# A change to a kernel

A Trainium2 kernel in Tile. Each change is traced through the code before it is run; then its result is given, and at the end why.

## The inputs

From the reference program:

~~~python
D_MODEL = 1024
BATCH = 1
SEQ = 1024
DEPTH = 1
GRID_W = 64
N_HEADS = 8
N_KV_HEADS = 2
HEAD_DIM = 64
ROPE_THETA = 10000.0
Q_BLOCK = 128
SSD_D_INNER = 1024
SSD_HEAD_DIM = 64
SSD_N_HEADS = SSD_D_INNER // SSD_HEAD_DIM
SSD_GROUPS = 2
SSD_HEADS_PER_GROUP = SSD_N_HEADS // SSD_GROUPS
SSD_D_STATE = 128
SSD_CONV_W = 5
SSD_CHUNK = 128
PEER_HEADS = 8
PEER_N_KEYS = 128
PEER_N_EXPERTS = PEER_N_KEYS * PEER_N_KEYS
PEER_D_QUERY = 256
PEER_D_HALF = PEER_D_QUERY // 2
PEER_TOPK = 16
PEER_TOKEN_BLOCK = 128
N_BRANCH = 2
EPS = 1e-6
ATT_Q_W = N_HEADS * HEAD_DIM
ATT_KV_W = N_KV_HEADS * HEAD_DIM
SSD_XBC_W = SSD_D_INNER + 2 * SSD_GROUPS * SSD_D_STATE
GATE_W = N_BRANCH * D_MODEL
IN_W = ATT_Q_W + 2 * ATT_KV_W + SSD_D_INNER + SSD_XBC_W + 2 * SSD_N_HEADS + GATE_W
kernel_name = 'hybrid_gqa_ssd_peer_encoder_block'
~~~

The reference program's inputs, by name, type and shape:

~~~text
x: float32 [1, 1024, 1024]
c: float32 [1, 1024]
ada_w: float32 [1, 1024, 6144]
ada_b: float32 [1, 6144]
norm1_w: float32 [1, 1024]
w_in: float32 [1, 1024, 5408]
q_gain: float32 [1, 64]
k_gain: float32 [1, 64]
conv_w: float32 [1, 5, 1536]
conv_b: float32 [1, 1536]
dt_bias_f: float32 [1, 16]
dt_bias_b: float32 [1, 16]
a_log_f: float32 [1, 16]
a_log_b: float32 [1, 16]
d_skip: float32 [1, 16]
ssd_norm_w: float32 [1, 1024]
w_attn_up: float32 [1, 512, 1024]
w_ssd_up: float32 [1, 1024, 1024]
w_out: float32 [1, 1024, 1024]
norm2_w: float32 [1, 1024]
peer_w_query: float32 [1, 1024, 2048]
peer_keys1: float32 [1, 8, 128, 128]
peer_keys2: float32 [1, 8, 128, 128]
peer_u: float32 [1, 16384, 1024]
peer_v: float32 [1, 16384, 1024]
final_norm_w: float32 [1024]
~~~

## The kernel

This version passes the check below. Parts that the changes do not touch are left out, as marked.

~~~python
from collections import deque
from contextlib import ExitStack
import numpy as np
import concourse.bass as bass
import concourse.tile as tile
from concourse import mybir
from concourse._compat import with_exitstack
F32 = mybir.dt.float32
FR = mybir.dt.float32r
BF = mybir.dt.bfloat16
I32 = mybir.dt.int32
U32 = mybir.dt.uint32
AF = mybir.ActivationFunctionType
OP = mybir.AluOpType
AX = mybir.AxisListType
PSUM = bass.MemoryType.PSUM
D = 1024
S = 1024
TB = 384
NT = S // 128
NB = -(-TB // 128)
TA = S - TB
TQ = NB * 128
NJ = -(-TA // 512)
W2 = TA // NJ
CUTS = [(0, TQ)] + [(TQ + j * W2, W2) for j in range(NJ)]
EPS = 1e-6
NEG = -3.0e38
EG = 3
NPARK = 72
BSTEP = 3
FSTEP = 2
NROW = 9
VG = 4
ROUTE = 2.3
QPOOL = 2
RSTEPS = 18
LEAD = 0.0
GTB = 1
PB = 7
NGA = 4
GB = 6
RDVE = 1
HOLD = 8
NAT = 8
DGET = 1.6
DLOAD = 1.6
WR = 3
NW = 1
KEEP = 4
SB = 3
NSTG = 2
WH = 2
WL = 2
VB = 3
M0 = 2
TBLK = max(w for w in range(4, 65, 4) if TA % w == 0)
C_ADAB, C_N1, C_N2, C_FN, C_SN, C_CW, C_CB, C_DS, C_QG, C_KG = 0, 48, 56, 64, 72, 80, 140, 152, 160, 161
N_COLS = 162
K_ID, K_SEL, K_ONE, K_FOLD, N_KA = 0, 128, 640, 768, 832
K_BSEL, K_QSEL, N_KN, K_HSEL, K_U, K_L, K_GT, K_LT, N_KB = 0, 32, 544, 544, 1568, 1696, 1824, 1952, 2080
K_IO, K_I50, N_KR = 0, 128, 178
PARKED = [c for c in range(128) if (c + 1) * NPARK // 128 > c * NPARK // 128]
PAIRS = [(a, b) for a in range(16) for b in range(16) if (a + 1) * (b + 1) <= 16]
LENS = [16 // (a + 1) for a in range(16)]
STARTS = [sum(LENS[:a]) for a in range(16)]
NCAND = len(PAIRS)
# ... lines 68 to 87 left out
    kr = np.zeros((128, N_KR), np.float32)
# ... lines 89 to 91 left out
def rope_tables():
    inv = (np.float32(10000.0) ** (-np.arange(0, 32, 2, dtype=np.float32) / np.float32(32))).astype(np.float32)
    t = np.arange(S)
    row, col = (t // 64).astype(np.float32), (t % 64).astype(np.float32)
    tab = np.zeros((2, 128, S), np.float32)
    for p in range(128):
        d = p % 64
        ang = (row if d < 32 else col) * inv[d % 16]
        tab[0, p] = np.cos(ang)
        tab[1, p] = np.sin(ang) * (-1.0 if d % 32 < 16 else 1.0)
    return tab
@with_exitstack
def block(ctx, tc, A, out, dbg=None):
    nc = tc.nc
    dbg = dbg or {}
    V, ACT, PE, POOL = nc.vector, nc.scalar, nc.tensor, nc.gpsimd
    RSPLIT = [None, (V, POOL), (V, V)][RDVE]
    def dump(name, i, ap):
        if name in dbg:
            nc.sync.dma_start(dbg[name][i], ap)
    def pool(name, side="left", space=None):
        kw = {"space": space} if space is not None else {"side": side}
        return tc.alloc_tile_pool(name=name, bufs=1, reuse_waits="tile", **kw)
    dram = ctx.enter_context(tc.tile_pool(name="dram", bufs=1, space=bass.MemoryType.DRAM))
    const = ctx.enter_context(tc.tile_pool(name="const", bufs=1))
    ka = const.tile([128, N_KA], F32, name="ka")
    nc.sync.dma_start(ka, A["ka"])
    cols = const.tile([128, N_COLS], F32, name="cols")
    nc.sync.dma_start(cols, A["cols"])
    rows = const.tile([128, 64], F32, name="rows")
    nc.sync.dma_start(rows, A["rows"].to_broadcast([128, 64]))
    mod = const.tile([128, 48], F32, name="mod")
    A1 = const.tile([128, 8], F32, name="A1")
    A2 = const.tile([128, 8], F32, name="A2")
    ident = ka[:, K_ID:K_ID + 128]
    one = ka[:, K_ONE:K_ONE + 128]
    def scratch(shape, name):
        return dram.tile(shape, F32, name=name)
# ... lines 130 to 139 left out
    def manual(*engines):
        m = tc.manual_schedule(engines={getattr(mybir.EngineType, e) for e in engines})
        m.__enter__()
        return lambda: m.__exit__(None, None, None)
    def f32(t):
        return t.bitcast(F32)
    def v2(ap):
        return ap.rearrange("p (s w) -> p s w", s=2)
    def split(src, hi, lo, eng=None):
        ACT.copy(hi, src)
        (eng or POOL).tensor_tensor(lo, src, f32(hi), op=OP.subtract)
    wp = pool("wp")
    def weights(src, kd, eng=None):
        hi = wp.tile([128, 8, 128], FR, name="wh", bufs=WH)
        lo = wp.tile([128, 8, 128], FR, name="wl", bufs=WL)
        for k in range(0, kd, 4):
            raw = wp.tile([128, 4, 128], F32, name="wr", bufs=WR)
            nc.sync.dma_start(raw, src[:, k:k + 4])
            split(raw, hi[:, k:k + 4], lo[:, k:k + 4], eng and eng[k // 4])
        return hi, lo
    def mm3(o, w, x, first, last):
        (wh, wl), (xh, xl) = w, x
        PE.matmul(o, lhsT=wh, rhs=xh, start=first, stop=False)
        PE.matmul(o, lhsT=wh, rhs=xl, start=False, stop=False)
        PE.matmul(o, lhsT=wl, rhs=xh, start=False, stop=last)
    def sums(sq, acc, n, first, last, sel=None):
        q = n // 4
        for i in range(4):
            PE.matmul(acc[32 * i:32 * i + 32, :q], lhsT=one[:, 0:32] if sel is None else sel,
                      rhs=sq[:, i * q:(i + 1) * q], start=first, stop=last)
    def rstd(p, acc, n, scale, bufs=1):
        q = n // 4
        t, r, w = (p.tile([128, q], F32, name=f"rstd{i}_{q}", bufs=bufs) for i in range(3))
        V.tensor_scalar(t, acc[:, :q], scale, EPS, op0=OP.mult, op1=OP.add)
        ACT.activation(r, t, AF.Sqrt)
        V.reciprocal(r, r)
        for _ in range(2):
            V.tensor_tensor(w, r, r, op=OP.mult)
            V.scalar_tensor_tensor(w, w, -0.5, t, op0=OP.mult, op1=OP.mult)
            V.scalar_tensor_tensor(r, w, 1.5, r, op0=OP.add, op1=OP.mult)
        return r
    def rbcast(o, rs, n, sel=None):
        q = n // 4
        w = n if n <= 512 else n // 2
        for i in range(4):
            s, at = divmod(i * q, w)
            dst = o[:, s, at:at + q] if n > 512 else o[:, at:at + q]
            PE.matmul(dst, lhsT=(ka[:, K_SEL + 128 * i:K_SEL + 128 * (i + 1)] if sel is None else sel[:, 128 * i:128 * (i + 1)]),
                      rhs=rs, start=True, stop=True, skip_group_check=True)
        return o if n > 512 else o[:, :n]
    psA = pool("psA", space=PSUM)
    def P2():
        return psA.tile([128, 2, 512], F32, name="pa", bufs=3)
    def P1():
        return psA.tile([128, 512], F32, name="pb", bufs=2)
    hp = pool("hp", "right")
    hh = hp.tile([128, 8, S], FR, name="hh")
    hl = hp.tile([128, 8, S], FR, name="hl")
    p0 = pool("p0")
    def ada(i0, i1, new, cs):
        for i in range(i0, i1):
            at = new()
            nc.sync.dma_start(at, A["adaT"][i])
            V.scalar_tensor_tensor(at, at, 1.0, cs, op0=OP.mult, op1=OP.mult, accum_out=mod[:, i:i + 1])
        V.tensor_add(mod[:, i0:i1], mod[:, i0:i1], cols[:, C_ADAB + i0:C_ADAB + i1])
    def condition(cs):
        nc.sync.dma_start(cs, A["cv"].to_broadcast([128, D]))
        ACT.activation(cs, cs, AF.Silu)
        return cs
    def at_tile():
        return p0.tile([128, D], F32, name="at", bufs=NAT)
    done = manual("DVE", "Pool", "Activation")
    cs = condition(p0.tile([128, D], F32, name="cs"))
    def shift_scale(m):
        ada(m, m + 1, at_tile, cs)
        ada(8 + m, 9 + m, at_tile, cs)
        V.scalar_tensor_tensor(A1[:, m:m + 1], mod[:, 8 + m:9 + m], 1.0, cols[:, C_N1 + m:C_N1 + m + 1], op0=OP.add, op1=OP.mult)
    for m in range(2):
        shift_scale(m)
    xt = p0.tile([128, 8, S], F32, name="xt")
    for m in range(8):
        nc.sync.dma_start(xt[:, m], A["xT"][:, m])
    FIRST = (4, 0, 1)
    acc = P1()
    for m in range(8):
        sq = p0.tile([128, S], F32, name="sq", bufs=2)
        ACT.activation(sq, xt[:, m], AF.Square)
        sums(sq, acc, S, m == 0, m == 7)
    raws = [p0.tile([128, 8, 128], F32, name="w3r", bufs=2) for _ in range(2)]
# ... lines 229 to 232 left out
    for raw in raws:
        W3.append([p0.tile([128, 8, 128], FR, name=n, bufs=2) for n in ("w3h", "w3l")])
        split(raw, *W3[-1])
    rb = p0.tile([128, S], F32, name="rb")
# ... lines 237 to 244 left out
        for (wh, wl), o in zip(W3, O3):
# ... lines 246 to 252 left out
    def w_in(m, dest):
        wh, wl = weights(A["wi"][m], 8)
        for j in range(2):
            o = dest(j)
            for kd in range(8):
                js = slice(j * 512, (j + 1) * 512)
                mm3(o, (wh[:, kd], wl[:, kd]), (hh[:, kd, js], hl[:, kd, js]), kd == 0, kd == 7)
            yield j, o
    pq = pool("pq", "right")
    qs = [pq.tile([128, S], FR, name=f"qs{h}") for h in range(8)]
    kh = [pq.tile([128, S], FR, name=f"kh{h}") for h in range(2)]
    kl = [pq.tile([128, S], FR, name=f"kl{h}") for h in range(2)]
    vs = pq.tile([128, 8, 2, 2, 64], FR, name="vs")
    pr = pool("pr")
    kb = pr.tile([128, N_KN], F32, name="kb")
    nc.sync.dma_start(kb, A["kb"][:, :N_KN])
    cos = pr.tile([128, S], F32, name="cos")
    sin = pr.tile([128, S], F32, name="sin")
    nc.sync.dma_start(cos, A["rope"][0])
    nc.sync.dma_start(sin, A["rope"][1])
    def raw_tile(m):
        raw = pr.tile([128, S], F32, name="raw", bufs=5)
        o = P2()
        for j, oj in w_in(m, lambda j: o[:, j]):
            ACT.copy(raw[:, j * 512:(j + 1) * 512], oj)
        return raw
    def norms(m, raw):
        sq = pr.tile([128, S], F32, name="sq")
        ACT.activation(sq, raw, AF.Square)
        acc = P1()
        sums(sq, acc, S, True, True, kb[:, K_BSEL:K_BSEL + 32])
        return m, raw, rstd(pr, acc, S, 1.0 / 64, 3)
    def values_of(raw):
        o = P2()
        for b in range(8):
            PE.transpose(o[:, b // 4, (b % 4) * 128:(b % 4 + 1) * 128], raw[:, b * 128:(b + 1) * 128], ident)
        ov = o.rearrange("p s (b k d) -> p (s b) k d", b=4, k=2)
        ACT.copy(vs[:, :, :, 0, :], ov)
        V.tensor_tensor(vs[:, :, :, 1, :], ov, f32(vs)[:, :, :, 0, :], op=OP.subtract)
    def heads(m, raw, r):
        rb = rbcast(P2(), r, S, kb[:, K_QSEL:K_QSEL + 512])
        g = cols[:, C_KG:C_KG + 1] if m == 4 else cols[:, C_QG:C_QG + 1]
        V.scalar_tensor_tensor(v2(raw), v2(raw), g, rb, op0=OP.mult, op1=OP.mult)
        sw = pr.tile([128, S], F32, name="sw")
        V.stream_shuffle(sw, raw, list(range(16, 32)) + list(range(16)))
        POOL.tensor_tensor(raw, raw, cos, op=OP.mult)
        V.tensor_tensor(sw, sw, sin, op=OP.mult)
        V.tensor_tensor(raw, raw, sw, op=OP.add)
# ... lines 301 to 316 left out
    for m, o in zip(FIRST, O3):
        raw = pr.tile([128, S], F32, name="raw", bufs=5)
# ... lines 319 to 337 left out
    dr = drp.tile([32, S], F32, name="dr")
    pc = pool("pc")
    half = pc.tile([128, 12], F32, name="half")
    V.tensor_scalar(half, cols[:, C_CB:C_CB + 12], 0.5, None, op0=OP.mult)
    def conv_tiles():
        for m in (8, 9, 10, 11, 12, 0, 1, 2, 3, 4, 5, 6, 7):
            if m == 12:
                for j, o in w_in(18, lambda j: psB.tile([128, 512], F32, name="w", bufs=1)):
# ... lines 346 to 348 left out
            pad = pc.tile([128, S + 4], F32, name="pad")
            POOL.memset(pad[:, 0:2], 0.0)
            POOL.memset(pad[:, S + 2:S + 4], 0.0)
            for j, o in w_in(6 + m, lambda j: psB.tile([128, 512], F32, name="w", bufs=1)):
                ACT.copy(pad[:, 2 + j * 512:2 + (j + 1) * 512], o)
            cv = pc.tile([128, S], F32, name="cv", bufs=2)
# ... lines 355 to 360 left out
            th = pc.tile([128, S], F32, name="th")
# ... lines 362 to 366 left out
    def probabilities(g, qb):
        for r in range(4):
            h = 4 * g + r
            o = psB.tile([128, 2, 512], F32, name="s", bufs=2)
# ... lines 371 to 374 left out
            st = pt.tile([128, 4], F32, name="st", bufs=6)
            V.tensor_reduce(st[:, 0:1], o, axis=AX.XY, op=OP.max)
            V.tensor_scalar(st[:, 1:2], st[:, 0:1], -0.125, None, op0=OP.mult)
            p = pt.tile([128, S], F32, name="p", bufs=PB)
# ... lines 379 to 382 left out
    def values(g, qb, P):
        oo = psB.tile([128, 512], F32, name="oo")
        def halves_of(sb):
            tp = psB.tile([128, 512], F32, name="tp", bufs=2)
            for r in range(4):
                PE.transpose(tp[:, r * 128:(r + 1) * 128], P[r][:, sb * 128:(sb + 1) * 128], ident)
            th = pt.tile([128, 512], FR, name="th", bufs=2)
            tl = pt.tile([128, 512], FR, name="tl", bufs=2)
            split(tp, th, tl, V)
            return th, tl
# ... lines 393 to 399 left out
        low = pt.tile([64, 512], F32, name="low")
        ACT.copy(low, oo[64:128, :])
        at = pt.tile([128, 2, 128], F32, name="at")
# ... lines 403 to 406 left out
    def gate_tiles():
        for m in range(24 - NGA, 24):
            t = pc.tile([128, S], F32, name="cv", bufs=2)
            for j, o in w_in(19 + m, lambda j: psB.tile([128, 512], F32, name="w", bufs=1)):
                ACT.copy(t[:, j * 512:(j + 1) * 512], o)
            nc.sync.dma_start(g_d[m - 8], t)
            yield
    def columns():
        yield from conv_tiles()
        yield from gate_tiles()
    conv = columns()
    vals = iter(())
    for g in range(2):
        for qb in range(8):
            P = []
# ... lines 422 to 429 left out
    for _ in vals:
        pass
    for _ in conv:
# ... lines 433 to 439 left out
    def C2():
        return psC.tile([128, 2, 512], F32, name="pa", bufs=2)
    def C1():
        return psC.tile([128, 512], F32, name="pb", bufs=4 - NW)
    kbp = pool("kbp")
    kb = kbp.tile([128, N_KB], F32, name="kb")
# ... lines 446 to 448 left out
    mr = kbp.tile([128, 2, 128], FR, name="mr")
    dtp = pool("dtp")
    av = dtp.tile([128, 8, 32], F32, name="av")
    avh = dtp.tile([128, 8, 32], FR, name="avh")
    avl = dtp.tile([128, 8, 32], FR, name="avl")
    dt = dtp.tile([128, 8, 32], F32, name="dt")
    dd = dtp.tile([128, 8, 32], F32, name="dd")
    tot = dtp.tile([128, 8, 32], F32, name="tot")
    ysum = dtp.tile([128, S // 4], F32, name="ysum")
# ... lines 458 to 460 left out
    def W1():
        return spare[0]() if spare else psC.tile([128, 512], F32, name="w", bufs=NW)
    part1 = []
    def fill():
        for m in range(24 - NGA):
            for j, o in w_in(19 + m, lambda j: W1()):
                t = ss.tile([128, 512], F32, name="zg", bufs=2)
# ... lines 468 to 477 left out
        am = p.tile([128, 8, S], FR, name="am")
        la1.append(p)
        la1.append(part1)
        for m in range(4):
            for j in range(2):
                js = slice(j * 512, (j + 1) * 512)
                t = p.tile([128, 512], F32, name="gt", bufs=3)
                nc.sync.dma_start(t, att_d[:, m, js])
                split(t, am[:, m, js], am[:, 4 + m, js], V)
        for m in range(8):
            wh, wl = weights(A["wau"][m], 4)
            part1.append(p.tile([128, S], F32, name="mh", bufs=8))
            for j in range(2):
                js = slice(j * 512, (j + 1) * 512)
                gt = p.tile([128, 512], F32, name="gt", bufs=3)
# ... lines 493 to 501 left out
    def step(k):
        nonlocal steps
        for _ in range(min(k, steps - KEEP)):
            steps -= 1
            next(filler, None)
    def discretize():
# ... lines 508 to 511 left out
        w5 = wd.tile([128, 5, 8, 32], F32, name="w5")
# ... lines 513 to 517 left out
        V.tensor_scalar(s_, e_, 2.0, None, op0=OP.add)
        V.reciprocal(s_, s_)
        V.tensor_tensor(s_, s_, e_, op=OP.mult)
        V.tensor_tensor(q_, s_, s_, op=OP.mult)
# ... lines 522 to 524 left out
        V.scalar_tensor_tensor(p_, p_, 1.0, s_, op0=OP.add, op1=OP.mult)
        V.tensor_scalar(vv, vv, 0.0, None, op0=OP.max)
        V.scalar_tensor_tensor(dt, p_, 2.0, vv, op0=OP.mult, op1=OP.add)
        ea = wd.tile([128, 32], F32, name="ea")
# ... lines 529 to 540 left out
        V.tensor_tensor(dd, dd, dt, op=OP.mult)
# ... lines 542 to 546 left out
    def tokens(c):
        cl = slice(c * 128, (c + 1) * 128)
        xc = ss.tile([128, 12, 128], F32, name="xc", bufs=2)
        nc.sync.dma_start(xc, xs_d[:, :, cl])
        o = C2()
        for m in range(8):
            PE.transpose(o[:, m // 4, (m % 4) * 128:(m % 4 + 1) * 128], xc[:, m], ident)
        xk = ss.tile([128, D], F32, name="xk")
        ACT.copy(v2(xk), o)
        return xc, xk
    def states(c, d, xc, xk):
# ... lines 558 to 560 left out
        bk = ss.tile([128, 256], F32, name="bk")
        ACT.copy(bk, o[:, :256])
        xd = ss.tile([128, D], F32, name="xd")
# ... lines 564 to 569 left out
    def advance(src, o, c, d):
        dst = ss.tile([128, D], F32, name="St", bufs=2)
        if src is None:
            ACT.copy(v2(dst), o)
            return dst
        t = ss.tile([128, D], F32, name="adv")
        V.tensor_tensor(t.rearrange("p (h d) -> p h d", h=16), src.rearrange("p (h d) -> p h d", h=16),
                        tot[:, c, 16 * d:16 * d + 16].unsqueeze(2).to_broadcast([128, 16, 64]), op=OP.mult)
        V.tensor_tensor(v2(dst), o, v2(t), op=OP.add)
        return dst
    def outputs(c, xc, xk, Sf):
# ... lines 581 to 585 left out
        cb = ss.tile([128, 2, 2, 128], F32, name="cb")
# ... lines 587 to 592 left out
        dec = ss.tile([16, 2, 128], F32, name="dec")
        ACT.activation(dec, o[0:16, :256].rearrange("p (d l) -> p d l", d=2), AF.Exp)
        Sb = None
        if c < 7:
            Sb = ss.tile([128, D], F32, name="Sb")
# ... lines 598 to 600 left out
        for g in range(2):
            R = []
            for d, msk in ((0, mU), (1, mL)):
                for nm, src in (("h", avh), ("l", avl)):
                    r = ss.tile([128, 8, 128], FR, name=f"r{d}{nm}")
# ... lines 606 to 613 left out
            E = ss.tile([128, 8, 128], F32, name="E")
            ACT.activation(E.rearrange("p (s h) l -> p s (h l)", s=2), o, AF.Exp)
            M = ss.tile([128, 8, 128], F32, name="M", bufs=2)
# ... lines 617 to 633 left out
            de = ss.tile([128, 2, 512], F32, name="de", bufs=2)
# ... lines 635 to 643 left out
            yt = ss.tile([128, 4, 128], F32, name="yt", bufs=2)
# ... lines 645 to 651 left out
            zt = ss.tile([128, 4, 128], F32, name="zt")
# ... lines 653 to 664 left out
    def cl_(c):
        return slice(c * 128, (c + 1) * 128)
# ... lines 667 to 683 left out
    def P2():
        return psD.tile([128, 2, 512], F32, name="pa", bufs=2)
    def P1():
        return psD.tile([128, 512], F32, name="pb", bufs=4)
    def flat(ap):
        return ap.rearrange("p s w -> p (s w)")
    spare.append(P1)
    r = rstd(dtp, ysum, S, 1.0 / D)
    for _ in range(KEEP // 2):
        next(filler, None)
    rb = flat(rbcast(P2(), r, S))
# ... lines 695 to 699 left out
    bx = bp.tile([128, NB, 128], F32, name="bx")
    bidx = bp.tile([128, NB, 128], I32, name="bidx")
    bg = bp.tile([128, NB, 128], F32, name="bg")
# ... lines 703 to 706 left out
    def firsts(nm, dt):
        return [la.tile([128, TQ], dt, name="b" + nm, bufs=8) for _ in range(8)]
    def others(nm, dt):
        return [hx.tile([128, TA], dt, name="a" + nm, bufs=8) for _ in range(8)]
    def halves(nm, dt):
        return list(zip(firsts(nm, dt), others(nm, dt)))
    def part(x, m, t0, n):
        return x[m][0][:, t0:t0 + n] if t0 + n <= TQ else x[m][1][:, t0 - TB:t0 - TB + n]
    def long(name, bufs=2):
        return (lt if name == "t" else lg).tile([128, S], F32, name=name, bufs=bufs)
    def spread(t, hi, lo, m):
        for t0, n in ((0, TQ), (TQ, S - TQ)):
            split(t[:, t0:t0 + n], part(hi, m, t0, n), part(lo, m, t0, n), None if t0 else V)
    def product(w, xh, xl, consume):
        wh, wl = w
        for t0, n in CUTS:
            o = P1()[:, :n]
            for kd in range(8):
                mm3(o, (wh[:, kd], wl[:, kd]), (part(xh, kd, t0, n), part(xl, kd, t0, n)), kd == 0, kd == 7)
            consume(t0, n, o)
# ... lines 727 to 738 left out
    for _ in filler:
# ... lines 740 to 743 left out
    def side(k):
        return lg.tile([128, (TQ, TA)[k]], F32, name=f"gt{k}", bufs=2)
    ml = la1.tile([128, 8, S], FR, name="am")
    mh = []
    for m in range(8):
# ... lines 749 to 752 left out
        mh.append(la1.tile([128, S], FR, name="mh", bufs=8))
        def gate(t0, n, o):
            c0 = TQ if t0 else 0
            gt = gts[t0 > 0]
            c = slice(c0, c0 + gt.shape[-1])
            V.tensor_tensor(gt[:, t0 - c0:t0 - c0 + n], o, gt[:, t0 - c0:t0 - c0 + n], op=OP.mult)
            if t0 + n == c.stop:
                V.tensor_tensor(gt, gt, part1[m][:, c], op=OP.add)
                split(gt, mh[m][:, c], ml[:, m, c])
                dump("merged", (m, slice(None), c), gt)
        product(weights(A["wsu"][m], 8), yh, yl, gate)
    x1 = halves("h", F32)
    squares = {}
    def total(lo, acc):
        if lo in squares:
            m, sq = squares.pop(lo)
            sums(sq, acc, sq.shape[-1], m == 0, m == 7)
    def mixed_out(cuts, acc):
        lo, hi = cuts[0][0], sum(cuts[-1])
        W, O = {}, {}
        def begin(m):
            W[m] = weights(A["wo"][m], 8)
            O[m] = [P1()[:, :n] for _, n in cuts]
        def onto(m, kds):
            wh, wl = W[m]
            for (t0, n), o in zip(cuts, O[m]):
                for kd in kds:
                    mm3(o, (wh[:, kd], wl[:, kd]), (mh[kd][:, t0:t0 + n], ml[:, kd, t0:t0 + n]), kd == 0, kd == 7)
# ... lines 781 to 800 left out
    def normed(cuts, acc):
# ... lines 802 to 806 left out
        rb = rbcast(P1() if n <= 512 else P2(), r, n)
        rbs = [rb] if n <= 512 else [rb[:, j, :n // 2] for j in range(2)]
        yield
        for m in range(8):
# ... lines 811 to 816 left out
            if lo == 0:
# ... lines 818 to 820 left out
                hc = lg.tile([128, NB, 128], F32, name="hc", bufs=2)
                ACT.copy(hc, o[:, :NB * 128].rearrange("p (b c) -> p b c", b=NB))
                nc.sync.dma_start(h2t_d[:, :, m * 128:m * 128 + 128].rearrange("b p c -> p b c"), hc)
            dump("h2", (m, slice(None), slice(lo, hi)), h)
            yield
    ends = CUTS[:1], CUTS[1:]
    accs = P1(), P1()
    for _ in mixed_out(ends[0], accs[0]):
        pass
    xh, xl = ([[b, None] for b in firsts(nm, FR)] for nm in "hl")
    norm = normed(ends[0], accs[0])
    for m, _ in enumerate(mixed_out(ends[1], accs[1])):
        next(norm, None)
        if m > 1:
            next(norm, None)
    for _ in norm:
# ... lines 837 to 840 left out
    kr = rt.tile([128, N_KR], F32, name="kr")
    nc.sync.dma_start(kr, A["kr"])
    iota = kr[:, K_IO:K_IO + 128]
    for nm, x in zip("hl", (xh, xl)):
# ... lines 845 to 849 left out
    best = [bw.tile([128, 4, 2, 8, 16], F32, name="best", bufs=2) for _ in range(2)]
    where = [bw.tile([128, 4, 2, 8, 16], U32, name="where", bufs=2) for _ in range(2)]
    sp = pool("sp", "right")
    keys = sp.tile([128, 16, 128], F32, name="keys")
    nc.sync.dma_start(keys, A["keys"])
    def query(w, q, cuts):
        wh, wl = w
        for t0, n in cuts:
            o = P1()[:, :n]
            for kd in range(8):
                mm3(o, (wh[:, kd], wl[:, kd]), (part(xh, kd, t0, n), part(xl, kd, t0, n)), kd == 0, kd == 7)
            ACT.copy(q[:, t0:t0 + n], o)
            yield n * 24 * 4.2e-4
    def score(m, q, blks):
        n = len(blks)
        s = sp.tile([128, n, 128], F32, name="s", bufs=SB)
        for i0 in range(0, n, 4):
            o = P1().rearrange("p (b k) -> p b k", b=4)
            some = blks[i0:i0 + 4]
            for i, b in enumerate(some):
                PE.matmul(o[:, i], lhsT=q[:, b * 128:(b + 1) * 128], rhs=keys[:, m], start=True, stop=True, skip_group_check=True)
            ACT.copy(s[:, i0:i0 + len(some)], o[:, :len(some)])
        return s
    def top(m, s, b):
        h, x = divmod(m, 2)
        t = sp.tile([128, 128], F32, name="st", bufs=2)
        v, w = best[b // 4][:, b % 4, x, h], where[b // 4][:, b % 4, x, h]
        V.max(v[:, 0:8], s)
        V.match_replace(t, v[:, 0:8], s, NEG)
        V.max(v[:, 8:16], t)
        V.max_index(w[:, 0:8], v[:, 0:8], s)
        V.max_index(w[:, 8:16], v[:, 8:16], t)
    def new_q():
        return sp.tile([128, S], F32, name="q", bufs=2)
    norm = normed(ends[1], accs[1])
    next(norm)
    for m in range(16):
        q = new_q()
        for _ in query(weights(A["wq"][m], 8), q, CUTS[:1]):
# ... lines 889 to 892 left out
        for b in range(NB):
            top(m, s[:, b], b)
    psD.release()
    psE = pool("psE", space=PSUM)
    def P1():
        return psE.tile([128, 512], F32, name="pb", bufs=6)
    def wide():
        return psE.tile([128, 2, 512], F32, name="gx")
    routed = {}
    ready = []
    def route(blk):
        def T(shape, name, dt=F32, bufs=1):
            return rd.tile(shape, dt, name=name, bufs=bufs)
# ... lines 906 to 908 left out
        V.tensor_scalar(fi[:, 0], fi[:, 0], 128.0, None, op0=OP.mult)
        cand = T([128, 8, NCAND], "rc")
        cidx = T([128, 8, NCAND], "rx")
        for a in list(range(5)) + [5, 8]:
            na = {5: 3, 8: 8}.get(a, 1)
            nb = LENS[a]
            s0 = STARTS[a]
            for src, dst in ((v, cand), (fi, cidx)):
                if nb > 1:
                    V.tensor_tensor(dst[:, :, s0:s0 + na * nb].rearrange("p h (a b) -> p h a b", a=na),
# ... lines 919 to 926 left out
        for h in range(8):
            tmp = T([128, NCAND], "ru", bufs=2)
            a, b, c = sc[:, h, 0:8], sc[:, h, 8:16], cand[:, h]
            V.max(a, c)
# ... lines 931 to 939 left out
        g = T([128, 8, 16], "rg")
        V.tensor_tensor(g, sc, sc[:, :, 0:1].to_broadcast([128, 8, 16]), op=OP.subtract)
        ACT.activation(g, g, AF.Exp)
        oh = {}
        def picked(h):
            V.tensor_reduce(ex[:, h], oh.pop(h), axis=AX.X, op=OP.add)
        for h in range(8):
            oh[h] = T([128, 16, NCAND], "ro", bufs=2)
            V.tensor_tensor(oh[h], kr[:, K_I50:K_I50 + NCAND].unsqueeze(1).to_broadcast([128, 16, NCAND]),
                            pf[:, h].unsqueeze(2).to_broadcast([128, 16, NCAND]), op=OP.is_equal)
            POOL.tensor_tensor(oh[h], oh[h], cidx[:, h:h + 1].to_broadcast([128, 16, NCAND]), op=OP.mult)
            yield
            if h:
# ... lines 953 to 955 left out
        sm = T([128, 8, 2], "rm")
        V.tensor_reduce(sm[:, :, 0:1], g, axis=AX.X, op=OP.add)
        V.reciprocal(sm[:, :, 1:2], sm[:, :, 0:1])
        V.tensor_tensor(g, g, sm[:, :, 1:2].to_broadcast([128, 8, 16]), op=OP.mult)
        gf = g.rearrange("p h k -> p (h k)")
        dump("ex", blk, exf)
        dump("gw", blk, gf)
        if blk < NB:
            V.tensor_copy(bidx[:, blk], exf)
            V.tensor_copy(bx[:, blk], exf)
            V.tensor_copy(bg[:, blk], gf)
            ready.append(blk)
            yield
            return
# ... lines 970 to 978 left out
    def across(ef):
        o = P1()
        for i in range(3):
            PE.transpose(o[:, i * 128:(i + 1) * 128], ef[:, i], ident)
        ig = ip.tile([128, 3, 128], F32, name="rig", bufs=NT - TB // 128)
        ACT.copy(ig.rearrange("p a b -> p (a b)"), o[:, :384])
        return ig
    def final(p, src, t0, n, x1):
        tl = slice(t0, t0 + n)
        nc.sync.dma_start(x1, x1_d[:, :, tl])
        acc = P1()
        for m in range(8):
            V.scalar_tensor_tensor(x1[:, m], src[m // 4][:, m % 4], mod[:, 40 + m:41 + m], x1[:, m], op0=OP.mult, op1=OP.add)
            sq = p.tile([128, n], F32, name="fsq", bufs=2)
            ACT.activation(sq, x1[:, m], AF.Square)
            sums(sq, acc, n, m == 0, m == 7)
        yield "v"
        r = rstd(p, acc, n, 1.0 / D)
        yield "v"
        rb = rbcast(P1(), r, n)
        for m in range(8):
            V.scalar_tensor_tensor(x1[:, m], x1[:, m], cols[:, C_FN + m:C_FN + m + 1], rb, op0=OP.mult, op1=OP.mult)
        nc.sync.dma_start(out[:, :, tl], x1)
    def fetched():
        zb = [rt.tile([128, 4, 160], F32, name=f"zb{i}") for i in range(2)]
# ... lines 1004 to 1006 left out
        def rows(tab, idx):
            r = rt.tile([128, D], F32, name="br", bufs=NROW)
            POOL.indirect_dma_start(out=r, out_offset=None, in_=A[tab],
                                    in_offset=bass.IndirectOffsetOnAxis(ap=idx, axis=0))
            return r
        def drain(keep):
            while sum(n for n, _ in ahead) > keep:
                yield from ahead.pop(0)[1]()
        for b in range(NB):
            assert b in ready
            a = rt.tile([128, 128], F32, name="ba", bufs=2)
            ixt = rt.tile([128, 128], I32, name="ixt", bufs=2)
            aT = rt.tile([128, 128], F32, name="aT")
            st = rt.tile([128, D], F32, name="br", bufs=NROW)
            nc.sync.dma_start(st, h2t_d[b])
            hrow = []
            def begin(st=st, hrow=hrow):
                hrow.append(wide())
                ACT.copy(hrow[0], v2(st))
                return
                yield
            def dot(s, r, a=a, hrow=hrow):
                V.scalar_tensor_tensor(v2(r), v2(r), 1.0, hrow[0], op0=OP.mult, op1=OP.mult, accum_out=a[:, s:s + 1])
                return
                yield
            def flipped(b=b, ixt=ixt):
                o = P1()
                PE.transpose(o[:, :128], bx[:, b], ident)
                V.tensor_copy(ixt, o[:, :128])
            def weights_of(b=b, a=a, aT=aT):
                ACT.activation(a, a, AF.Gelu_apprx_tanh)
                V.tensor_tensor(a, a, bg[:, b], op=OP.mult)
                yield "u"
                o = P1()
                PE.transpose(o[:, :128], a, ident)
                ACT.copy(aT, o[:, :128])
            ahead.append((0, begin))
            for s in range(128):
                r = rows("u", bidx[:, b, s:s + 1])
                ahead.append((1, lambda s=s, r=r, dot=dot: dot(s, r)))
                yield from drain(NROW - 1)
                if s == 96:
                    flipped()
                yield "u"
            ahead.append((0, weights_of))
            acc = []
            def add(i, R, aT=aT, acc=acc):
                if not acc:
                    acc.append(wide())
                z = zb[i // VG % 2]
                if i % VG == 0:
                    ACT.copy(z[:, :, 31:31 + 32 * VG:32], aT.rearrange("p (g i) -> p g i", g=4)[:, :, i:i + VG])
                at = 31 + 32 * (i % VG) - i
                for h in range(2):
# ... lines 1061 to 1065 left out
            def finish(b=b, acc=acc):
                s = rt.tile([128, D], F32, name="bacc")
                ACT.copy(v2(s), acc[0])
                yield "v"
                o = [P1().rearrange("p (m t) -> p m t", m=4) for _ in range(2)]
                for m in range(8):
                    PE.transpose(o[m // 4][:, m % 4], s[:, m * 128:(m + 1) * 128], ident)
                x1 = rt.tile([128, 8, 128], F32, name="bacc")
                yield "v"
                yield from final(rt, o, b * 128, 128, x1)
            for i in range(32):
                R = []
                for g in range(4):
                    R.append(rows("v", ixt[:, 32 * g + i:32 * g + i + 1]))
                    yield from drain(NROW - 2 - g)
                    yield "v"
                ahead.append((4, lambda i=i, R=R, add=add: add(i, R)))
            ahead.append((0, finish))
        yield from drain(0)
        while ahead:
            yield from ahead.pop(0)[1]()
    fetch = fetched()
    credit = 0.0
    gone = 0
    def step_fetch():
        nonlocal gone
        gone += 1
        return next(fetch, None)
    def pump(k):
        nonlocal credit
        credit += k
        while credit >= 1:
            credit -= 1
            step_fetch()
# ... lines 1100 to 1108 left out
    def load():
        src = next(sources, None)
        if src is not None:
            loaded.append(weights(src, 8, halves_by))
    load()
    load()
    def hidden_parts(c):
# ... lines 1116 to 1123 left out
        a = dn.tile([128, TA], F32, name="a", bufs=2)
# ... lines 1125 to 1128 left out
    def parking():
        for i, c in enumerate(PARKED):
            for a in hidden_parts(c):
                if a is not None:
                    nc.sync.dma_start(a_d[i], a)
                yield
    park = parking()
    def quad(ig, t):
        x = gp.tile([128, 2, 4, 128], F32, name="quad", bufs=GB)
        V.tensor_tensor(x, iota.unsqueeze(1).unsqueeze(1).to_broadcast([128, 2, 4, 128]),
                        ig[:, 0:2, t:t + 4].unsqueeze(3).to_broadcast([128, 2, 4, 128]), op=OP.is_equal)
        if t // 4 % 4 < QPOOL:
            POOL.tensor_tensor(x[:, 1], x[:, 1], ig[:, 2, t:t + 4].unsqueeze(2).to_broadcast([128, 4, 128]), op=OP.mult)
        else:
            for j in range(4):
                ACT.activation(x[:, 1, j], x[:, 1, j], AF.Identity, scale=ig[:, 2, t + j:t + j + 1])
        return x
    def place(stg, q, x):
        o = P1()
        ov = o.rearrange("p (i t) -> p i t", t=4)
        for j in range(4):
            PE.matmul(ov[:, :, j], lhsT=x[:, 1, j], rhs=x[:, 0, j], start=True, stop=True, skip_group_check=True)
        w = 128 // NSTG
        for k in range(NSTG):
            ACT.copy(stg[k][:, :, q * 4:q * 4 + 4], ov[:, w * k:w * k + w])
    part_us = 6 * TA * 4.5e-4
    park_dma = (DLOAD + TA * 2.5e-3 / 1.6 * DLOAD / 1.6) / 4
    at_pe = at_dve = at_dma = 0.0
    parks = early = 0
    def feed():
        nonlocal at_pe, at_dve, at_dma
        if not early:
            at_dma = max(at_pe, at_dve)
        while at_dma < max(at_pe, at_dve):
            kind = step_fetch()
            if kind is None:
                at_dma = 1e9
                break
            at_dma += DGET
            if kind == "u":
                at_dve += 1.25
            else:
                at_pe += 0.46
    def run(job, us):
        nonlocal at_dve
        next(job, None)
        at_dve += us
        feed()
    def parked_part():
        nonlocal parks, at_pe, at_dma
        parks += 1
        at_pe += part_us
        at_dma += park_dma
        next(park, None)
    def hide(us, lead=0.0):
        nonlocal at_pe
        at_pe += us
        while at_pe < at_dve + lead and parks < 4 * NPARK - HOLD:
            parked_part()
        feed()
    def route_first():
        nonlocal early
        for blk in range(NB):
            for _ in route(blk):
                yield
            early = 1
    rest = range(NB, NT)
    tops = deque()
    rout = route_first()
    done = manual("PE", "DVE", "Pool")
    def follow(us):
        nonlocal at_pe
        at_pe += us
        feed()
        while at_dve < at_pe:
            if tops:
                top(*tops.popleft())
                run(iter(()), 1.4)
            if at_dve < at_pe:
                if next(rout, 0) == 0:
                    run(iter(()), at_pe - at_dve)
                else:
                    run(iter(()), ROUTE)
    q0 = None
    for m in range(17):
        if m < 16:
            q = new_q()
            for us in query(loaded.popleft(), q, CUTS[1:]):
                follow(us)
            load()
            at_dma += DLOAD
        if q0 is not None:
            s = score(m - 1, q0, rest)
            follow(0.22 * len(rest))
            tops.extend((m - 1, s[:, i], b) for i, b in enumerate(rest))
        q0 = q
        if m < 16:
            for _ in range(4):
                parked_part()
                follow(0.0)
    while tops:
        top(*tops.popleft())
        run(iter(()), 1.4)
        hide(0.0)
    for _ in rout:
        run(iter(()), ROUTE)
        hide(0.0)
    sp.release()
    b0 = TB // 128
    crossed = {}
    halves_by = RSPLIT
    for blk in rest:
        steps = 0
        for _ in route(blk):
# ... lines 1243 to 1249 left out
    for blk in sorted(routed):
        crossed[blk] = across(routed.pop(blk))
    rd.release()
    bw.release()
    gp = pool("gp", "right")
    stg = None
    def placed():
        nonlocal stg
        t, x = made.pop(0)
        if t % TBLK == 0:
            stg = [gp.tile([128, 128 // NSTG, TBLK], F32, name="stg", bufs=NSTG + 1) for _ in range(NSTG)]
        place(stg, t % TBLK // 4, x)
        if (t + 4) % TBLK == 0:
            w = 128 // NSTG
            for u in range(NSTG):
                nc.sync.dma_start(G_d[:, t // TBLK, w * u:w * u + w], stg[u])
    made = []
    for t in range(TB, S, 4):
        blk = t // 128
        made.append((t - TB, quad(crossed[blk], t % 128)))
        run(iter(()), 1.4)
        at_dma += 0.8
        if len(made) == GB:
            placed()
            hide(0.9)
        else:
            hide(0.0)
    while made:
        placed()
    done()
    gp.release()
    ip.release()
    d2 = pool("d2")
    acc = d2.tile([128, 8, TA], F32, name="acc")
    groups = [range(i, min(i + EG, 128)) for i in range(0, 128, EG)]
    MIX = 3 * EG * TA * 4.5e-4
# ... lines 1286 to 1288 left out
    W = {}
    def turns(grp):
        full = [k for k in range(len(grp)) if grp[k] not in PARKED]
        return full[:1] + [k for k in range(len(grp)) if grp[k] in PARKED] + full[1:]
    jobs = []
    def tick(us, dma=0.0):
        nonlocal at_pe, at_dma
        if jobs:
            jobs.pop(0)()
        at_pe += us
        at_dma += dma
        feed()
    def hidden(c):
        for a in hidden_parts(c):
            tick(part_us, DLOAD / 4)
        return a
    def parked(c):
        a = dn.tile([128, TA], F32, name="a", bufs=2)
        nc.sync.dma_start(a, a_d[PARKED.index(c)])
        return a
    def weigh(c, a, gt):
        av_ = a.rearrange("p (b t) -> p b t", t=TBLK)
        V.tensor_tensor(av_, av_, gt, op=OP.mult)
        wh = d2.tile([128, TA], FR, name="Wh", bufs=EG + 1)
        wl = d2.tile([128, TA], FR, name="Wl", bufs=EG + 1)
        split(a, wh, wl, V)
        W[c] = (wh, wl)
    T = {}
    def vtab(c, u):
        raw = d2.tile([128, 4, 128], F32, name="vr", bufs=VB)
        nc.sync.dma_start(raw, A["v"][128 * c:128 * (c + 1), 512 * u:512 * u + 512].rearrange("p (a b) -> p a b", a=4))
        hi = d2.tile([128, 4, 128], FR, name=f"vh{u}", bufs=EG)
        lo = d2.tile([128, 4, 128], FR, name=f"vl{u}", bufs=EG)
        split(raw, hi, lo, V)
        T[c, u] = (hi, lo)
        nonlocal at_dma
        at_dma += DLOAD / 2
    def mixed(grp, halves=(range(NJ),), during={}, after=None):
        seq = [grp[i] for i in turns(grp)]
        for hv, m in [(hv, m) for hv in halves for m in range(8)]:
            for j in hv:
                js = slice(j * W2, (j + 1) * W2)
                o = P1()[:, :W2]
                for n, c in enumerate(seq):
                    wh, wl = W[c]
                    vh, vl = T[c, m // 4]
                    mm3(o, (vh[:, m % 4], vl[:, m % 4]), (wh[:, js], wl[:, js]), n == 0, n == len(grp) - 1)
                if after is not None:
                    after(m, j, js, o)
                elif grp is groups[0]:
                    ACT.copy(acc[:, m, js], o)
                else:
                    V.tensor_tensor(acc[:, m, js], acc[:, m, js], o, op=OP.add)
            if m in during:
                during[m]()
            tick(MIX)
    done = manual("DVE", "Pool")
    def places(grp):
        gt = d2.tile([128, TA // TBLK, EG, TBLK], F32, name="gt", bufs=GTB)
        nc.sync.dma_start(gt[:, :, :len(grp)], G_d[:, :, grp[0]:grp[-1] + 1])
        return gt
    gt = places(groups[0])
    parks = 4 * NPARK - parks
    at_dma += load_dma * EG
    for i, _ in enumerate(park):
        tick(part_us, park_dma)
        if parks - 1 - i in groups[0]:
            vtab(parks - 1 - i, 0)
    for gi, grp in enumerate(groups):
        if gi:
            gt = places(grp)
            at_dma += load_dma * (len(grp) + sum(c in PARKED for c in grp))
        todo = turns(grp)
        c0 = grp[todo[0]]
        a0 = parked(c0) if c0 in PARKED else hidden(c0)
        def w0():
            weigh(c0, a0, gt[:, :, todo[0]])
        if gi == 0:
            w0()
        else:
            during = {M0: w0}
            for k, c in enumerate(grp):
                during[4 + k] = lambda c=c: vtab(c, 0)
            mixed(groups[gi - 1], during=during)
        jobs.extend(lambda c=c: vtab(c, 1) for c in grp)
        for k in todo[1:]:
            c = grp[k]
            if c in PARKED:
                weigh(c, parked(c), gt[:, :, k])
                tick(0)
            else:
                weigh(c, hidden(c), gt[:, :, k])
    while jobs:
        tick(0)
    pump(10 ** 4)
    done()
    for m in range(8):
        x1 = rt.tile([128, TA], F32, name="br", bufs=NROW)
        nc.sync.dma_start(x1, x1_d[:, m, TB:])
        V.scalar_tensor_tensor(acc[:, m], acc[:, m], mod[:, 40 + m:41 + m], x1, op0=OP.mult, op1=OP.add)
    total = [P1(), None]
    def last(m, j, js, o):
        x = acc[:, m, js]
        V.scalar_tensor_tensor(x, o, mod[:, 40 + m:41 + m], x, op0=OP.mult, op1=OP.add)
        sq = rt.tile([128, W2], F32, name="br", bufs=NROW)
        ACT.activation(sq, x, AF.Square)
        if m == 0 and j:
            total[1] = P1()
        sums(sq, total[j], W2, m == 0, m == 7)
        if m == 7:
            rb = rbcast(P1(), rstd(rt, total[j], W2, 1.0 / D), W2)
# ... lines 1400 to 1413 left out
_INS = ["xT", "cv", "adaT", "wi", "wau", "wsu", "wo", "wq", "keys", "u", "uT", "v", "cols", "rows", "ka", "kb", "kr", "rope"]
def lay_out(x, c, ada_w, ada_b, norm1_w, w_in, q_gain, k_gain, conv_w, conv_b, dt_bias_f, dt_bias_b, a_log_f, a_log_b,
            d_skip, ssd_norm_w, w_attn_up, w_ssd_up, w_out, norm2_w, peer_w_query, peer_keys1, peer_keys2, peer_u, peer_v,
            final_norm_w):
    def tiles(w):
        k, n = w.shape
        return w.reshape(k // 128, 128, n // 128, 128).transpose(2, 1, 0, 3).reshape(n // 128, 128, k)
    def col(a):
        return a.reshape(-1, 128).T
# ... lines 1423 to 1425 left out
    cols = np.concatenate([
        col(ada_b[0]), col(norm1_w[0]), col(norm2_w[0]), col(final_norm_w), col(ssd_norm_w[0]),
        conv_w[0].T.reshape(12, 128, 5).transpose(1, 0, 2).reshape(128, 60), col(conv_b[0]),
        col(np.repeat(d_skip[0], 64)), col(np.tile(q_gain[0], 2)), col(np.tile(k_gain[0], 2))], axis=1)
# ... lines 1430 to 1438 left out
_SHAPES = {"wi": (43, 128, 8, 128), "wsu": (8, 128, 8, 128), "wo": (8, 128, 8, 128), "wq": (16, 128, 8, 128)}
def build(nc, arrays, out, dbg=None):
    A = {}
    for n in _INS:
        a = arrays[n]
        A[n] = nc.dram_tensor(n, a.shape, mybir.dt.from_np(a.dtype), kind="ExternalInput").ap()
    with tile.TileContext(nc) as tc:
        block(tc, A, out, dbg)
def prepare(inputs):
    arr = lay_out(**{n: np.asarray(a) for n, a in inputs.items()})
    return {n: np.ascontiguousarray(a.reshape(_SHAPES.get(n, a.shape))) for n, a in arr.items()}
def kernel(**inputs):
    import concourse.bacc as bacc
    from concourse.bass_utils import run_bass_kernel_spmd
    arrays = prepare(inputs)
    nc = bacc.Bacc("TRN2", target_bir_lowering=False, num_devices=1)
    out = nc.dram_tensor("out", (128, 8, S), F32, kind="ExternalOutput").ap()
    build(nc, arrays, out)
    r = run_bass_kernel_spmd(nc, [arrays], core_ids=[0])
    o = r.results[0]["out"]
    return np.ascontiguousarray(o.transpose(2, 1, 0).reshape(1, S, D))
~~~

## The check

Each version is built for the chip and then run in the instruction-level simulator with its race detector on. The run must end, and the outputs must be finite and agree with the reference within bounds. A version can fail by a data race, a semaphore race, a deadlock, NaN or inf, wrong values, a read of memory that it has not written, or a refusal by the build. The simulator fills memory that was never written with NaN and refuses most reads of bytes that still belong to an earlier tile. Tile gives a tile its slot at its first write; tiles of one tag take their slots in the order in which the code first writes them, while other ready work may be reordered; a deadlock over slots is found when the kernel is built.

## Change 1, to the kernel above

~~~diff
--- before.py
+++ after.py
@@ -32,7 +32,7 @@
 FSTEP = 2
 NROW = 9
 VG = 4
-ROUTE = 2.3
+ROUTE = 1.9
 QPOOL = 2
 RSTEPS = 18
 LEAD = 0.0
@@ -840,7 +840,6 @@
     rt = pool("rt", "right")
     kr = rt.tile([128, N_KR], F32, name="kr")
     nc.sync.dma_start(kr, A["kr"])
-    iota = kr[:, K_IO:K_IO + 128]
     for nm, x in zip("hl", (xh, xl)):
         for p, a in zip(x, others(nm, FR)):
             p[1] = a
@@ -894,8 +893,13 @@
             top(m, s[:, b], b)
     psD.release()
     psE = pool("psE", space=PSUM)
+    io = psE.tile([128, 512], F32, name="io")
+    ACT.copy(io[:, :N_KR], kr)
+    iota, i50 = io[:, K_IO:K_IO + 128], io[:, K_I50:K_I50 + NCAND]
+    banks = [0, 0]
     def P1():
-        return psE.tile([128, 512], F32, name="pb", bufs=6)
+        banks[0] += banks[1]
+        return psE.tile([128, 512], F32, name="io" if banks[0] % 6 == 5 else "pb", bufs=1 if banks[0] % 6 == 5 else 5)
     def wide():
         return psE.tile([128, 2, 512], F32, name="gx")
     routed = {}
@@ -945,7 +949,7 @@
             V.tensor_reduce(ex[:, h], oh.pop(h), axis=AX.X, op=OP.add)
         for h in range(8):
             oh[h] = T([128, 16, NCAND], "ro", bufs=2)
-            V.tensor_tensor(oh[h], kr[:, K_I50:K_I50 + NCAND].unsqueeze(1).to_broadcast([128, 16, NCAND]),
+            V.tensor_tensor(oh[h], i50.unsqueeze(1).to_broadcast([128, 16, NCAND]),
                             pf[:, h].unsqueeze(2).to_broadcast([128, 16, NCAND]), op=OP.is_equal)
             POOL.tensor_tensor(oh[h], oh[h], cidx[:, h:h + 1].to_broadcast([128, 16, NCAND]), op=OP.mult)
             yield
@@ -986,16 +990,28 @@
     def final(p, src, t0, n, x1):
         tl = slice(t0, t0 + n)
         nc.sync.dma_start(x1, x1_d[:, :, tl])
-        acc = P1()
+        yield "w"
+        yield "w"
+        yield "w"
         for m in range(8):
-            V.scalar_tensor_tensor(x1[:, m], src[m // 4][:, m % 4], mod[:, 40 + m:41 + m], x1[:, m], op0=OP.mult, op1=OP.add)
-            sq = p.tile([128, n], F32, name="fsq", bufs=2)
-            ACT.activation(sq, x1[:, m], AF.Square)
-            sums(sq, acc, n, m == 0, m == 7)
-        yield "v"
+            V.scalar_tensor_tensor(x1[:, m], src[:, m // 4, m % 4], mod[:, 40 + m:41 + m], x1[:, m], op0=OP.mult, op1=OP.add)
+        yield "w"
+        o = wide()
+        acc = o[:, 0]
+        for m in range(0, 8, 2):
+            some = []
+            for _ in range(2):
+                some.append(p.tile([128, n], F32, name="fsq", bufs=2))
+                ACT.activation(some[-1], x1[:, m + len(some) - 1], AF.Square)
+            yield "w"
+            for i, sq in enumerate(some):
+                sums(sq, acc, n, m + i == 0, m + i == 7)
+        yield "w"
         r = rstd(p, acc, n, 1.0 / D)
-        yield "v"
-        rb = rbcast(P1(), r, n)
+        yield "w"
+        yield "w"
+        yield "w"
+        rb = rbcast(o[:, 1], r, n)
         for m in range(8):
             V.scalar_tensor_tensor(x1[:, m], x1[:, m], cols[:, C_FN + m:C_FN + m + 1], rb, op0=OP.mult, op1=OP.mult)
         nc.sync.dma_start(out[:, :, tl], x1)
@@ -1035,8 +1051,11 @@
                 V.tensor_copy(ixt, o[:, :128])
             def weights_of(b=b, a=a, aT=aT):
                 ACT.activation(a, a, AF.Gelu_apprx_tanh)
+                yield "w"
                 V.tensor_tensor(a, a, bg[:, b], op=OP.mult)
-                yield "u"
+                yield "w"
+                yield "w"
+                yield "w"
                 o = P1()
                 PE.transpose(o[:, :128], a, ident)
                 ACT.copy(aT, o[:, :128])
@@ -1065,13 +1084,14 @@
                 yield
             def finish(b=b, acc=acc):
                 s = rt.tile([128, D], F32, name="bacc")
+                yield "w"
                 ACT.copy(v2(s), acc[0])
-                yield "v"
-                o = [P1().rearrange("p (m t) -> p m t", m=4) for _ in range(2)]
+                yield "w"
+                yield "w"
+                o = wide().rearrange("p s (m t) -> p s m t", m=4)
                 for m in range(8):
-                    PE.transpose(o[m // 4][:, m % 4], s[:, m * 128:(m + 1) * 128], ident)
+                    PE.transpose(o[:, m // 4, m % 4], s[:, m * 128:(m + 1) * 128], ident)
                 x1 = rt.tile([128, 8, 128], F32, name="bacc")
-                yield "v"
                 yield from final(rt, o, b * 128, 128, x1)
             for i in range(32):
                 R = []
@@ -1164,6 +1184,8 @@
             if kind is None:
                 at_dma = 1e9
                 break
+            if kind == "w":
+                break
             at_dma += DGET
             if kind == "u":
                 at_dve += 1.25
@@ -1218,6 +1240,9 @@
             load()
             at_dma += DLOAD
         if q0 is not None:
+            while len(tops) > (SB - 1) * len(rest):
+                top(*tops.popleft())
+                run(iter(()), 1.4)
             s = score(m - 1, q0, rest)
             follow(0.22 * len(rest))
             tops.extend((m - 1, s[:, i], b) for i, b in enumerate(rest))
@@ -1267,7 +1292,7 @@
     for t in range(TB, S, 4):
         blk = t // 128
         made.append((t - TB, quad(crossed[blk], t % 128)))
-        run(iter(()), 1.4)
+        run(iter(()), 1.3)
         at_dma += 0.8
         if len(made) == GB:
             placed()
@@ -1277,6 +1302,7 @@
     while made:
         placed()
     done()
+    banks[1] = 1
     gp.release()
     ip.release()
     d2 = pool("d2")
@@ -1311,7 +1337,10 @@
         V.tensor_tensor(av_, av_, gt, op=OP.mult)
         wh = d2.tile([128, TA], FR, name="Wh", bufs=EG + 1)
         wl = d2.tile([128, TA], FR, name="Wl", bufs=EG + 1)
-        split(a, wh, wl, V)
+        ACT.copy(wh, a)
+        if jobs:
+            jobs.pop(0)()
+        V.tensor_tensor(wl, a, f32(wh), op=OP.subtract)
         W[c] = (wh, wl)
     T = {}
     def vtab(c, u):
@@ -1365,17 +1394,21 @@
             weigh(c0, a0, gt[:, :, todo[0]])
         if gi == 0:
             w0()
+            jobs.extend(lambda c=c: vtab(c, 1) for c in grp)
         else:
-            during = {M0: w0}
-            for k, c in enumerate(grp):
-                during[4 + k] = lambda c=c: vtab(c, 0)
+            def first(grp=grp):
+                jobs.append(lambda: vtab(grp[0], 0))
+                w0()
+            during = {M0: first}
+            for k, c in enumerate(grp[1:]):
+                during[5 + k] = lambda c=c: vtab(c, 0)
             mixed(groups[gi - 1], during=during)
-        jobs.extend(lambda c=c: vtab(c, 1) for c in grp)
+            jobs.extend(lambda c=c: vtab(c, 1) for c in grp)
         for k in todo[1:]:
             c = grp[k]
             if c in PARKED:
                 weigh(c, parked(c), gt[:, :, k])
-                tick(0)
+                feed()
             else:
                 weigh(c, hidden(c), gt[:, :, k])
     while jobs:
~~~

### Trace

1. Hunks in order.
- `ROUTE` 2.3 to 1.9: pacing of `rout` in `follow`.
- `iota` no longer a view of `kr`.
- New PSUM tile `io` (tag `io`, one bank) in `psE`, filled from `kr`; `iota`, `i50` are views of it; tag `pb` goes from 6 slots to 5; `P1` may return tag `io`.
- `route`: `is_equal` reads `i50` from PSUM.
- `final`: `src` is one wide tile; `acc` and `rb` use a new `wide()` tile, tag `gx`; `fsq` written in pairs.
- `weights_of`, `finish`: new yields of "w"; the transposes of `finish` go to `wide()`.
- `feed`: "w" ends the loop.
- Main loop: drains `tops` before `score`.
- Pacing 1.4 to 1.3; `banks[1] = 1` after `done()`.
- `weigh`: `split` inlined, a job popped in the middle.
- Group loop: `vtab(grp[0], 0)` moved to step `M0`; `tick(0)` becomes `feed()`.

2. PSUM space. `io` 1 bank, `pb` 5 banks, `gx` [128, 2, 512] fp32 is 2 banks: 8 of 8, as the 6 + 2 before. The `io` call in `P1` has the same shape and `bufs=1`, so it shares the bank.

3. Operands from `io`. `ACT.copy(io[:, :N_KR], kr)` writes columns 0..177 in fp32 before any reader in `route` or `quad`. `iota` is 0..127. `i50` is 128..128+NCAND; LENS sums to 16+8+5+4+3+2+2+2+8 = 50, so it ends at 178. The Trainium skill, page "PSUM — Partial Sum Buffer", allows VectorE one tensor input from PSUM and GpSimd none. In `route` the other input `pf` is defined in lines left out, and is unchanged by the diff. In `quad` the other is `ig`, from `ip`, filled out of PSUM by `ACT.copy`. The `POOL` lines take `oh`, `cidx`, `x`, `ig`, not `io`. Printed uses are legal.

4. Reuse of tag `io`. `banks[0]` stays 0 until `banks[1] = 1`; afterwards calls give 1, 2, 3, 4 (`pb`), 5 (`io`), 6..10, 11 (`io`). The last reader of the constants is `quad`, all traced before that line, so the slot is released first. In `last`, `total = [P1(), None]` may take `io`; the next `io` request is six calls later, at m = 5 of j = 0, while `total[0]` is summed until m = 7. That would be a one-slot cycle. Whether the call count puts `total[0]` on `io`, and the halves order, depend on lines left out (`hidden_parts`, `last`). Open.

5. Tag `gx` in `finish` and `final`: one slot, since `wide()` gives no `bufs` and the pool has `bufs=1`. Block b: `acc[0]` is read by `ACT.copy(v2(s), acc[0])`, then the transposes write tile o. In `final`, `src` is read by all eight `scalar_tensor_tensor` before `o = wide()` is first written by `sums`. `acc = o[:, 0]`, `rb` in `o[:, 1]`: `sums` writes q = 32 columns on four quadrants, `rstd` reads those 32, `rbcast` writes 128 columns of the other bank. This chain is linear.

6. Does another `gx` user interleave? `ahead` is popped in order and `yield from` runs `finish` to its end inside `drain`. Next in the queue is `begin` of block b+1, whose `hrow` is written after `finish` ends. Its readers, the `dot` calls, precede `weights_of` and `add` in the queue, so `acc` comes after them. No printed code outside `fetched` calls `wide`. The tag closes for printed lines; the matmuls of `add` are left out.

7. `fsq`, `bufs=2`: trip m = 0 writes two tiles from `x1[:, 0]`, `x1[:, 1]`, both summed before trip m = 2 writes; `start` at m+i = 0, `stop` at 7. Two live, two slots. Tag `bacc`: `s` is read by the transposes, then `x1` is written by DMA, as ordered in the code.

8. `pb` at five slots before `banks[1] = 1`. `finish` and `final` no longer hold `pb` tiles across yields. `flipped`, `weights_of`, `across`, `place`, `score`, `query` write and read their tile with no yield between. The count held by `hidden_parts` is left out.

9. Tag `s`, `bufs=SB` = 3; `len(rest)` = 5. The drain stops at 10 entries, two tiles; the new `s` is the third. This removes a possible cycle on the manual DVE order.

10. First group, tag `vh0` with `EG` = 3 slots. After the loop `parks = 288 - parks`, `vtab(parks - 1 - i, 0)` runs for 2, 1, 0 when at least 3 parts remain; `hide` stops at 280, `HOLD` = 8 remain unless earlier parts exceed that; the main loop adds 64. `route` steps left out may add more under the same bound. Unchanged.

11. Group gi, tag `vh0`/`vl0`. `mixed(groups[gi-1])` reads `T[c, m // 4]`, so u = 0 tables are read for m = 0..3. `during[M0]` fires after the matmuls of m = 2. `first` queues `vtab(grp[0], 0)` and calls `w0`. Are `jobs` empty at that point? Jobs of u = 1 for the previous group must have run before m = 4 and are popped earlier, by `weigh` and by the ticks in `hidden`. For group 0 (c = 0, 1, 2): c = 1 is parked (2·72//128 = 1 > 0), c = 2 gives 1 > 1 false. `weigh(1)` pops one, `hidden(2)` ticks pop the rest. With two parked and one full: two `weigh` pops, then `hidden(c0)` of the next group pops the third. So `jobs` holds only the new entry, and `weigh` pops it at once.

12. So at m = 2, `vtab(grp[0], 0)` writes a fourth `vh0` and `vl0` tile while all three slots hold the previous group's tables, still to be read by the matmuls of m = 3. `hi` is written on ACT, `lo` on DVE through `split(raw, hi, lo, V)`. The slot frees only after both j passes of m = 3 read it. DVE is under `manual("DVE", "Pool")`, so its order is the traced one: subtract into `vl0`, subtract into `wl`, then the `acc` adds of m = 3. For gi = 1 the evacuation is `ACT.copy`; for gi ≥ 2 it is DVE.

13. Is it a cycle? The m = 3 matmuls need old `W`, old `T` and two PSUM tiles (NJ = 2, W2 = 320). Those slots were held by earlier tiles of m = 0..2, whose adds precede the blocked subtract on DVE. With 5 + 1 slots, m = 3 takes free ones. `tick(MIX)` between may trace `P1` uses in `flipped`: PE writes, DVE reads behind the block, holding one slot only. PE and ACT are not in manual order here, so ready m = 3 matmuls can be scheduled. A `pb` first write traced earlier, the transpose in `weights_of`, would depend on a DVE multiply; three yields of "w" separate them, so they fall in different `feed` calls, and the multiply then precedes. The wait resolves: Tile delays the write until m = 3 has read. `T[c, 0]` keys are new c values, so `mixed` still reads the old entries.

14. `during[5]`, `during[6]` load `grp[1:]` after m = 3. Last group: 128 = 42·3 + 2, c = 126, 127; `grp[1:]` has one entry. `Wh` with 4 slots: 3 old plus `w0`. The jobs for u = 1 are queued after `mixed`, when old `vh1` readers are traced; the rest drain in `while jobs`.

15. Weighing. No fault is certain from printed lines. Possible, in order: a slot deadlock from `total[0]` landing on the single `io` slot (step 4), then the early `vl0` write on ordered DVE (step 12). The riskiest new access is that write, closed by the m = 3 matmuls needing nothing behind it on DVE and by `P1` having free slots. The forecast is a pass, with deadlock as the alternative.

Verdict before the run: it passes the check (chance of passing: 62 in 100).

### Result

The version passed the check. It also gave the right result on a Trainium2 chip.

## Why change 1 passed

A near version deadlocked:

~~~text
DeadlockException: Deadlock detected!
Tile s_13794 (needed by I-13800, InstTensorCopy from kernel.py::870) is waiting for a slot of tag 's' (without tag= or offset=, a tile's tag is its name) of pool 'sp' (bufs=3); all of that tag's slots are held by s_13198, s_13387, s_13584.
Tile wh_14058 (needed by I-14062, InstTensorCopy from kernel.py::149) is waiting for a slot of tag 'wh' (without tag= or offset=, a tile's tag is its name) of pool 'wp' (bufs=2); all of that tag's slots are held by wh_13867, wh_13968.
[cut]
~~~

From that version to this one:

~~~diff
--- before.py
+++ after.py
@@ -995,7 +995,8 @@
         yield "w"
         for m in range(8):
-            V.scalar_tensor_tensor(x1[:, m], src[m // 4][:, m % 4], mod[:, 40 + m:41 + m], x1[:, m], op0=OP.mult, op1=OP.add)
+            V.scalar_tensor_tensor(x1[:, m], src[:, m // 4, m % 4], mod[:, 40 + m:41 + m], x1[:, m], op0=OP.mult, op1=OP.add)
         yield "w"
-        acc = P1()
+        o = wide()
+        acc = o[:, 0]
         for m in range(0, 8, 2):
             some = []
@@ -1011,5 +1012,5 @@
         yield "w"
         yield "w"
-        rb = rbcast(P1(), r, n)
+        rb = rbcast(o[:, 1], r, n)
         for m in range(8):
             V.scalar_tensor_tensor(x1[:, m], x1[:, m], cols[:, C_FN + m:C_FN + m + 1], rb, op0=OP.mult, op1=OP.mult)
@@ -1088,7 +1089,7 @@
                 yield "w"
                 yield "w"
-                o = [P1().rearrange("p (m t) -> p m t", m=4) for _ in range(2)]
+                o = wide().rearrange("p s (m t) -> p s m t", m=4)
                 for m in range(8):
-                    PE.transpose(o[m // 4][:, m % 4], s[:, m * 128:(m + 1) * 128], ident)
+                    PE.transpose(o[:, m // 4, m % 4], s[:, m * 128:(m + 1) * 128], ident)
                 x1 = rt.tile([128, 8, 128], F32, name="bacc")
                 yield from final(rt, o, b * 128, 128, x1)
@@ -1240,4 +1241,7 @@
             at_dma += DLOAD
         if q0 is not None:
+            while len(tops) > (SB - 1) * len(rest):
+                top(*tops.popleft())
+                run(iter(()), 1.4)
             s = score(m - 1, q0, rest)
             follow(0.22 * len(rest))
~~~

The easiest place to break was tag `s` in pool `sp` with `bufs=SB` = 3, under `manual("PE", "DVE", "Pool")`. `score` writes a new `s` each trip. Its slot is freed only by `top`, which runs on DVE in traced order, and only as far as `follow` pops `tops`. If three `s` tiles still have entries in `tops`, the fourth write waits for readers traced later. The near version's message fits this state: s_13794 waits for a slot of tag `s`, and s_13198, s_13387, s_13584 hold all three. The wait on tag `wh` is likely a consequence.

The closing line is `while len(tops) > (SB - 1) * len(rest):`. With `rest = range(NB, NT)` = 5 blocks, at most 10 entries remain, which belong to two tiles, so the new `s` takes the third slot. The rule comes from the code and the message. The original kernel had no such drain and was likely protected only by its pacing, which `ROUTE` and the "w" break in `feed` alter.

The near version also held `P1()` tiles across yields in `finish` and `final`, with `pb` at five slots. The move to `wide()` removes that. The message is cut, so it does not show whether `pb` was in the cycle; the drain alone is not run. The deadlock arose at build, so no program existed. The passing version was also right on the chip.

The trace in hindsight. Step 9 decided it, though step 15 did not rank it and named the early `vl0` write as riskiest. Step 8 covered the `pb` side.

Step 13 is right on PE: "PE and ACT are not in manual order here" holds for the group loop, which runs under `manual("DVE", "Pool")`. One sentence of step 6 is false as worded: `final` is defined outside `fetched` and calls `wide()`. The printed code calls `final` only from `finish`, so the conclusion of the step stands.

Steps 3, 4, 6, 8 and 10 rested on left-out lines, and step 13's claim on `weights_of` was loosely argued. The pass settles the open doubts for these constants: `total[0]` does not land on the single `io` slot, the `vl0` wait resolves, and `pf` is a legal second input.

To carry over. When a change alters pacing constants or yields in a manually ordered region where tile readers are deferred through a queue, count the tiles of each tag still queued at every new first write against `bufs`. Also check which PSUM tiles are held across yields when their tag loses a slot.
